# A change to a kernel

A Trainium2 kernel in raw Bass. Each change is traced through the code before it is run; then its result is given, and at the end why.

## The inputs

From the reference program:

~~~python
D_MODEL = 1024
BATCH = 1
SEQ = 256
DEPTH = 4
N_MIXERS = 3
HEAD_DIM = 64
RMS_EPS = 1e-6
NSA_HEADS = 16
NSA_GROUPS = 4
NSA_REP = NSA_HEADS // NSA_GROUPS
NSA_KV = NSA_GROUPS * HEAD_DIM
CMP_BLOCK = 32
CMP_STRIDE = 16
CMP_HIDDEN = 256
SLC_BLOCK = 64
SLC_TOPK = 16
WINDOW = 512
WIN_QBLOCK = 128
NSA_Q_CHUNK = 64
NSA_IN = NSA_HEADS * HEAD_DIM + 6 * NSA_KV + 3 * NSA_HEADS
NSA_SPLITS = [NSA_HEADS * HEAD_DIM + i * NSA_KV for i in range(7)]
MOBA_HEADS = 16
MOBA_BLOCK = 256
MOBA_TOPK = 3
MOBA_Q_CHUNK = 32
CONV_WIDTH = 3
D_FF = -(-8 * D_MODEL // (3 * 256)) * 256
DEPTH_2 = 2
MEM_LEN = 256
N_MIXERS_2 = 2
N_LAYERS_A = (DEPTH_2 + 1) // 2
N_LAYERS_B = DEPTH_2 // 2
MEM_HEADS = 4
MEM_HEAD_DIM = 128
MEM_W = MEM_HEADS * MEM_HEAD_DIM
CHUNK = 128
A_WIDTH = D_MODEL
A_GROUPS = 8
A_GROUP_DIM = A_WIDTH // A_GROUPS
MLA_HEADS = 8
Q_LORA = 512
KV_LORA = 256
NOPE_DIM = 128
ROPE_DIM = 64
V_DIM = 128
QK_DIM = NOPE_DIM + ROPE_DIM
ROPE_BASE = 10000.0
Q_BLOCK = 128
def setup_inputs(seed=0):
    out = dict(first_inputs(seed))
    for name, value in second_inputs(seed + 1).items():
        if name != "x":
            out[name + "_2"] = value
    return out
def setup_inputs(seed=0):
    import zlib
    import numpy as np
    out = dict(_drawn_inputs(seed))
    spreads = {}
    factors = {'mem_norm_g_2': 3.344,
     'mem_qn_g_2': 4.887,
     'mem_kn_g_2': 3.466,
     'a_ln_b_2': 2.711,
     'b_q_norm_g_2': 3.79,
     'b_qn_g_2': 3.256,
     'b_kn_g_2': 5.362,
     'moe_b_group_2': 3.065,
     'moe_b_expert_2': 3.12}
    for name, (base, spread) in spreads.items():
        noise = np.random.default_rng([zlib.crc32(name.encode()), seed]).standard_normal(out[name].shape)
        drawn = base * np.exp(spread * noise) if base else spread * noise
        out[name] = __import__('jax').numpy.asarray(drawn.astype(out[name].dtype))
    for name, factor in factors.items():
        out[name] = (out[name] * factor).astype(out[name].dtype)
    return out
~~~

## The kernel

This version passes the check below. Parts that the changes do not touch are left out, as marked.

~~~python
import math
from contextlib import ExitStack
import concourse.bass as bass
import numpy as np
from concourse import mybir
from concourse.alu_op_type import AluOpType as ALU
F32 = mybir.dt.float32
F32R = mybir.dt.float32r
BF16 = mybir.dt.bfloat16
I32 = mybir.dt.int32
ACT = mybir.ActivationFunctionType
AX = mybir.AxisListType.X
P = 128
T = 2
S = T * P
D = 1024
KD = D // P
PIECE = 2048
RING = 3
# ... lines 20 to 30 left out
MLA_H, NOPE, ROPE, VD = 8, 128, 64, 128
QK = NOPE + ROPE
N_GROUP, PER_GROUP = 4, 8
N_EXPERT = N_GROUP * PER_GROUP
WHOLE = 4
# ... lines 36 to 40 left out
class Tally:
    def __init__(self):
        self.piece = 0
        self.fill = 0
        self.at = 0
        self.readers = [[]] * 4
# ... lines 47 to 52 stand in the diff
        self.norm = 0
        self.heads = 0
        self.h = 0
        self.outputs = 0
        self.halves = False
        self.job = 0
        self.unit = 0
        self.tables = 0
        self.owed = 0
    def flip_reader(self, act_fill_read, dve_fill_read):
        self.turn += 1
        if self.turn % 2:
            self.act_f += 1
# ... lines 66 to 71 stand in the diff
        self.dve_z += 0 if gelu else 1
        self.chunk_free.append((self.act_z, self.dve_z))
def build(nc, a, out):
    ctx = ExitStack()
    with ctx:
# ... lines 77 to 90 left out
        xh = sb("xh", [P, 12, S], F32R)
        xl = sb("xl", [P, 12, S], F32R)
# ... lines 93 to 119 left out
        ah = xh[:, 8:10, :]
        al = xl[:, 8:10, :]
# ... lines 122 to 138 left out
        gT = sb("gT", [P, P])
# ... lines 140 to 146 left out
        wr = z[:, :, 2608:2608 + KD * 36].rearrange("p i (k n) -> p i k n", k=KD)
        wrhl = sb("wrhl", [P, 2, KD, 72], F32R)
        wrh, wrl = wrhl[:, :, :, 0:36], wrhl[:, :, :, 36:72]
# ... lines 150 to 221 left out
        cosb = sb("cosb", [P, T, ROPE // 2])
# ... lines 223 to 234 left out
        split_tail = sem("split_tail")
# ... lines 236 to 240 left out
        h_ready = sem("h_ready")
        output_ready = sem("output_ready")
        silu_done = sem("silu_done")
        gated = sem("gated")
        gatedT = sem("gatedT")
        gated_head = sem("gated_head")
# ... lines 247 to 261 left out
        small_loaded = sem("small_loaded")
# ... lines 263 to 269 left out
        router_heads = sem("router_heads")
        router_split = sem("router_split")
        angles_ready = sem("angles_ready")
        sines_ready = sem("sines_ready")
# ... lines 274 to 344 left out
            return x[:, 0:8, :].rearrange("p a b -> p (a b)")
        def over(ap, shape, *at):
# ... lines 347 to 352 stand in the diff
                j = i // 3
# ... lines 354 to 359 left out
                if i % 3 == 0:
# ... lines 361 to 370 left out
                    e["nsa_queries"](j)
# ... lines 372 to 378 stand in the diff
                    e["gemm_in"](a["moba_w_in"][0], 0, KD, [(2048, 512)], zdst)
# ... lines 380 to 382 left out
                    e["gemm_out"](a["moba_w_out"][0], KD, begun=0)
                else:
# ... lines 385 to 388 left out
                    e["gemm_in"](a["conv_w_in"][0], 0, KD, [(512, 512)], zdst, between=lambda: e["conv"](0))
                    e["gemm_out"](a["conv_w_out"][0], KD, first=8, between=lambda: e["conv"](1))
                e["prep"](h_src, KD, G_FFN + 8 * i, "h")
                e["stats"](lambda t: h[:, t, :], D)
                e["glu"](11, lambda u, w, k0: a[("ffn_w_gate", "ffn_w_up")[w]][i, k0 * P:(k0 + 4) * P, bass.ds(u * FF, FF)]
# ... lines 394 to 400 stand in the diff
            e["stats"](lambda t: h[:, t, :], D)
            e["final_norm"]()
            e["gemm_in"](a["w_mem_kv_2"], 0, KD, [(0, 512)], lambda t, c, w: z[:, t, 1536 + c:1536 + c + w], back=2)
            e["gemm_in"](a["w_mem_kv_2"], 0, KD, [(512, 512)], lambda t, c, w: mv[:, t, c - 512:c - 512 + w], back=2,
                         between=lambda: e["norm_memory_keys"]())
# ... lines 406 to 536 left out
        def flips_of_pairs(src, col, dst, n, first=0):
# ... lines 538 to 576 left out
        width_of = []
# ... lines 578 to 583 left out
        def plan_in(w, k0, K, chunks, dst, gelu=False, back=1, defer=False, between=None, pick=None, at={}):
# ... lines 585 to 595 left out
        nothing = lambda *x, **y: None
# ... lines 597 to 599 left out
        walk(plan | dict(gemm_in=plan_in, gemm_out=lambda w, K, **_: width_of.extend([PIECE] * (K // 2)),
                         glu=lambda units, *x, **_: width_of.extend([PIECE] * (3 * units)),
# ... lines 602 to 611 left out
        def _(sp):
            c = Tally()
            def load(n, dsts, srcs):
                wait(sp, tail_made, raw_last[n] + 1)
                for dst, src in zip(dsts, srcs):
                    sp.dma_start(dst, src).then_inc(piece_loaded[raw_slot[n]], 16)
            def gemm_in(w, k0, K, chunks, dst, gelu=False, back=1, defer=False, between=None, pick=None, at={}):
                kp = min(K, 4)
                m = kp // 2
                for c0, width in chunks:
                    for k in range(0, K, kp):
                        slot = raw_at(c.piece)[:, 0:kp * width].rearrange("p (k n) -> p k n", k=kp)
                        if pick:
                            slot = slot.rearrange("p k (n x) -> p k n x", x=P)
                            src = pick(w)[:, k:k + kp]
                        else:
                            src = w.rearrange("(k p) n -> p k n", p=P)[:, k:k + kp, c0:c0 + width]
                        load(c.piece, [slot[:, 0:m], slot[:, m:kp]], [src[:, 0:m], src[:, m:kp]])
                        c.piece += 1
            def gemm_out(w, K, first=0, between=None, begun=None):
                for k in range(0, K, 2):
                    slot = raw_at(c.piece).rearrange("p (k n) -> p k n", k=2)
                    load(c.piece, [slot[:, i, :] for i in range(2)],
# ... lines 635 to 641 stand in the diff
                        sp.dma_start(to[:, :, w, :], up(u, w, k0).rearrange("(k p) n -> p k n", p=P))\
                            .then_inc(piece_loaded[slot], 16)
                def down_piece(u, slot):
                    to = raw[:, slot, :].rearrange("p (k n) -> p k n", k=2)
                    for j in range(2):
                        sp.dma_start(to[:, j, :], down(u, j)).then_inc(piece_loaded[slot], 16)
                n = c.piece
                for i in range(2):
                    sp.wait_ge(tail_made, n + i - RING + 1)
                    gate_up_piece(0, 4 * i, (n + i) % RING)
                if loaded:
                    loaded()
                n += 2
                with sp.Fori(1, units) as u:
                    m = 3 * u + (n - 3)
                    sp.wait_ge(tail_made, m - RING + 1)
                    gate_up_piece(u, 0, n % RING)
                    sp.wait_ge(tail_made, m - RING + 2)
                    gate_up_piece(u, 4, (n + 1) % RING)
                    sp.wait_ge(tail_made, m - RING + 3)
                    down_piece(u - 1, (n + 2) % RING)
                n += 3 * (units - 1)
                sp.wait_ge(tail_made, n - RING + 1)
                down_piece(units - 1, n % RING)
                c.piece = n + 1
                c.h += 4
            def nsa_compress(j):
# ... lines 669 to 674 left out
                for name in ("nsa_cmp_k_w1", "nsa_cmp_v_w1"):
                    w = a[name][j].rearrange("(j p) n -> p j n", p=P)
                    for b in range(2):
                        slot = raw_at(c.piece).rearrange("p (k n) -> p k n", k=8)
# ... lines 679 to 708 left out
            def moe(i):
# ... lines 710 to 717 left out
                def down_piece(n):
                    to = raw_at(c.piece).rearrange("p (j n) -> p j n", j=2)
                    load(c.piece, [to[:, j, :] for j in range(2)],
                         [a["moe_w_down_2"][i, expert[n], j * P:(j + 1) * P, :] for j in range(2)])
                    c.piece += 1
# ... lines 723 to 738 left out
            wait(sp, h_ready, c.h)
# ... lines 740 to 742 left out
        def _(pe):
# ... lines 744 to 755 left out
            def four(blocks, m, free):
                for s, v in c.readers[c.at]:
                    pe.wait_ge(s, v)
                for q, b in enumerate(blocks):
                    ins = nc.tensor.transpose(bank[4 + c.at][0:m, q * P:(q + 1) * P], b, ident[:, :])
                ins.then_inc(fill_ready, 1)
                c.readers[c.at] = free
                c.fill += 1
                c.at = (c.at + 1) % 4
            def prep(src, K, gain, source, first=0):
# ... lines 766 to 771 left out
                    pe.wait_ge(dve_z_read, c.dve_z)
                elif source == "o":
# ... lines 774 to 785 stand in the diff
                nc.tensor.matmul(y, x0, cols(head), start=start, stop=False)
                nc.tensor.matmul(y, x0, cols(tail), start=False, stop=False)
                return nc.tensor.matmul(y, x1, cols(head), start=False, stop=stop)
# ... lines 789 to 793 left out
            def chunk_piece(k0, K, k, width, rows=range(4), at={}):
                kp = min(K, 4)
                pair = 2 * (c.chunk % 2)
                pe.wait_ge(tail_made, c.piece + 1)
                s = c.piece % RING
                for kk in rows[0:kp]:
# ... lines 800 to 807 stand in the diff
                                    xl[:, x, t * P:(t + 1) * P],
                                    lambda r: r[:, s, kk * width:(kk + 1) * width],
                                    k + kk == 0, k + kk == K - 1)
                if kk == kp - 1:
                    ins.then_inc(piece_used, 1)
                    c.piece += 1
            def gemm_in(w, k0, K, chunks, dst, gelu=False, back=1, defer=False, between=None, pick=None, at={}):
                for c0, width in chunks:
                    chunk_bank_free()
                    for k in range(0, K, min(K, 4)):
                        chunk_piece(k0, K, k, width, at=at)
                        if between and not k:
                            between()
                    c.chunk_read(gelu)
            def early_tiles(f, b, ready):
                for s, v in ready:
# ... lines 824 to 829 stand in the diff
                c.fill += 1
                c.split += 1
            def out_half(k, t, last, splits):
                pe.wait_ge(split_tail, c.split_base + splits)
# ... lines 834 to 848 left out
            def gemm_out(w, K, first=0, between=None, begun=None):
# ... lines 850 to 853 left out
                for k in range(0 if begun is None else 4, K, 2):
                    pe.wait_ge(split_tail, c.split_base + k // 2 + 1)
                    pe.wait_ge(tail_made, c.piece + 1)
                    s = c.piece % RING
                    final = k == K - 2
# ... lines 859 to 865 left out
                    for i, (kk, t, hf) in enumerate(order):
# ... lines 867 to 874 left out
                        if final and kk == 1 and i < 7:
# ... lines 876 to 878 left out
                    if between and not k:
# ... lines 880 to 889 stand in the diff
                                        lambda r: r[:, slot, kk * 512:(kk + 1) * 512], k0 + kk == 0, k0 + kk == KD - 1)
                    ins.then_inc(piece_used, 1)
                def flip(v):
                    for t in range(T):
                        pe.wait_ge(gated, 2 * v + (t + 1))
                        for j in range(2):
# ... lines 896 to 902 stand in the diff
                    for i, (j, t, hf) in enumerate(order):
                        x0, x1 = ah[:, j, t * P:(t + 1) * P], al[:, j, t * P:(t + 1) * P]
                        y = bank[2 * t + hf][:, :]
                        at = j * 1024 + hf * 512
                        nc.tensor.matmul(y, x0, head[:, slot, at:at + 512], start=first and j == 0,
                                         stop=False, skip_group_check=True)
                        nc.tensor.matmul(y, x0, tail[:, slot, at:at + 512], start=False,
                                         stop=False, skip_group_check=True)
                        ins = nc.tensor.matmul(y, x1, head[:, slot, at:at + 512], start=False,
# ... lines 912 to 925 stand in the diff
                    pe.wait_ge(tail_made, n + 1)
                    gate_up_piece(0, base % RING)
                    flip(u + (v0 - 1))
                    pe.wait_ge(tail_made, n + 2)
# ... lines 930 to 941 stand in the diff
                c.piece += 1
                c.unit += units
                c.h += 4
                c.halves = True
# ... lines 946 to 1192 left out
            def moe(i):
                v0, c0 = c.unit, c.piece
                y0 = 8 * i
# ... lines 1196 to 1202 stand in the diff
                def scores():
                    pe.wait_ge(router_copied, i + 1)
# ... lines 1205 to 1231 left out
                def gather(k):
                    pe.wait_ge(picked, i + 1)
                    pe.wait_ge(row_tails, T * (i + 1))
                    wait(pe, slot_tails, KD * i + k)
                    pe.wait_ge(slot_weights_copied, i + 1)
                    for t in range(T):
                        nc.tensor.matmul(bank[7][:, :], row_h[:, t, k, :], pick[:, t, :], start=(t == 0), stop=False)
                        ins = nc.tensor.matmul(bank[7][:, :], row_l[:, t, k, :], pick[:, t, :], start=False, stop=(t == T - 1))
                    ins.then_inc(slots_gathered, 1)
# ... lines 1241 to 1277 left out
                def flip(n):
                    if n < WHOLE:
                        pe.wait_ge(gated, 2 * v0 + jobs_before(n + 1))
                        for j in range(2):
                            for t in range(T):
                                ins = nc.tensor.transpose(bank[6][:, j * S + t * P:j * S + (t + 1) * P],
                                                          actb[:, t, j * P:(j + 1) * P], ident[:, :])
                        ins.then_inc(gatedT, 2)
                    else:
                        b = spot(n, 0)
                        pe.wait_ge(gated, 2 * v0 + jobs_before(n) + 1)
                        for j in range(2):
                            ins = nc.tensor.transpose(bank[6 + b][:, j * P:(j + 1) * P], actb[:, b, j * P:(j + 1) * P],
                                                      ident[:, :])
                        ins.then_inc(gatedT, 1)
                def down_piece(n, beside=None):
# ... lines 1294 to 1306 left out
                    for j in range(2):
                        for s in tiles_of(n):
                            b = spot(n, s)
                            x0, x1 = ah[:, j, b * P:(b + 1) * P], al[:, j, b * P:(b + 1) * P]
# ... lines 1311 to 1345 left out
                for n in range(1, N_EXPERT):
                    if n > 1:
                        pe.wait_ge(gated, 2 * v0 + jobs_before(n if n <= WHOLE else n - 1))
# ... lines 1349 to 1351 left out
                    if n in (2, 3):
                        gather(4 * (n - 2))
                    gate_up_piece(n, 1, {1: lambda: gather(4 * (n - 2) + 1)} if n in (2, 3) else {})
                    if n == 1:
                        weights_of_slots()
# ... lines 1357 to 1366 stand in the diff
                c.h += 4
                c.halves = True
# ... lines 1369 to 1371 left out
            walk(dict(setup=setup, late_setup=late_setup, last_setup=nothing, prep=prep, stats=stats, gemm_in=gemm_in, gemm_out=gemm_out, glu=glu,
                      load_memory=nothing, norm_memory_keys=norm_memory_keys, memory_keys=memory_keys, nsa_blocks=nsa_blocks,
# ... lines 1374 to 1380 left out
        def _(act):
            c = Tally()
            def make_head(n, width):
                act.wait_ge(piece_loaded[raw_slot[n]], 32 * raw_turn[n])
                wait(act, piece_used, n - RING + 1)
                nc.scalar.activation(head[:, n % RING, 0:width], raw_at(n)[:, 0:width], ACT.Copy).then_inc(head_made, 1)
# ... lines 1387 to 1398 left out
            def setup():
# ... lines 1400 to 1405 left out
                nc.scalar.activation(gT[:, 0:EARLY], bank[0][:, 0:EARLY], ACT.Copy).then_inc(gains_ready, 1)
                act.wait_ge(gains_ready, 1)
            def late_setup():
# ... lines 1409 to 1415 stand in the diff
                nc.scalar.activation(sinb[:, :, :], ang[:, 0, :, :], ACT.Sin)
                nc.scalar.activation(cosb[:, :, :], ang[:, 0, :, :], ACT.Sin, scale=0.5).then_inc(sines_ready, 1)
            def prep(src, K, gain, source, first=0):
                if not first:
# ... lines 1420 to 1435 stand in the diff
                    c.at = (c.at + 1) % 4
                    c.split += 1
# ... lines 1438 to 1440 left out
            def stats(src, width):
                wait(act, h_ready, c.h)
                for t in range(T):
                    n = T * c.norm + t
                    wait(act, squares, n - 1)
                    nc.scalar.activation(junk[:, t, 0:width], src(t), ACT.Square, accum_out=ss[:, n:n + 1]).then_inc(squares, 1)
                c.norm += 1
            def chunk_out(norm, chunk, dst, gelu):
# ... lines 1449 to 1452 left out
                for t in range(T if gelu else 1):
                    r = T * norm + t
                    y = dst(t, c0, width)
                    nc.scalar.activation(y, as_dst(bank[pair + t][:, 0:width], y), ACT.Gelu if gelu else ACT.Copy, scale=rstd[:, r:r + 1]).then_inc(act_z_read, 1)
# ... lines 1457 to 1480 left out
            def gemm_out(w, K, first=0, between=None, begun=None):
                for k in range(0 if begun is None else 2, K, 2):
                    step()
                    if between and k == (0 if begun is None else 2):
                        between()
# ... lines 1486 to 1492 stand in the diff
                    for t in range(T):
                        nc.scalar.activation(sil[:, t, :], bank[first + t][:, 0:FF], ACT.Silu,
                                             scale=rstd[:, r + t:r + t + 1]).then_inc(silu_done, 1)
                def gated_heads(v):
                    for t in range(T):
                        act.wait_ge(gatedT, 2 * v + (t + 1))
                        nc.scalar.activation(ah[:, :, t * P:(t + 1) * P],
                                             bank[6 + t][:, 0:2 * P].rearrange("p (j s) -> p j s", j=2),
                                             ACT.Copy).then_inc(gated_head, 1)
                def head_of(u, m):
                    act.wait_ge(piece_loaded[m % RING], 32 * u + 32 * (m // RING + 1))
                    act.wait_ge(piece_used, 3 * u + (m - RING + 1))
# ... lines 1505 to 1510 stand in the diff
                base = c.piece
                def unit(u, more):
                    m = base - 3
                    head_of(u, m + 2)
                    gated_heads(u + (v0 - 1))
                    head_of(u, m + 3)
                    act.wait_ge(piece_used, 3 * u + (m + 2))
                    silu(u)
                    if more:
                        head_of(u, m + 4)
                with act.Fori(1, units - 1) as u:
                    unit(u, True)
                unit(units - 1, base + 3 * (units - 1) + 1 < len(width_of))
                c.piece = base + 3 * (units - 1)
                gated_heads(v0 + units - 1)
                step()
                c.unit += units
                c.h += 4
            def flips(todo):
                for blocks, dst, m, scale in todo:
# ... lines 1531 to 1539 left out
            def attend(part, jobs, beside={}):
                units = units_of(jobs)
                for i in range(len(units) + 3):
# ... lines 1543 to 1557 left out
                    if 2 <= i < len(units) + 2:
# ... lines 1559 to 1561 left out
                        nc.scalar.activation(probsT_of(u)[:, 0:w], bank[4 + u % 2][:, 0:w], ACT.Copy).then_inc(probT_copied, 1)
# ... lines 1563 to 1719 left out
            def moe(i):
# ... lines 1721 to 1733 left out
                def gated_heads(n):
                    act.wait_ge(gatedT, 2 * v0 + jobs_before(n + 1))
                    if n < WHOLE:
                        nc.scalar.activation(ah[:, :, :], bank[6][:, :].rearrange("p (j s) -> p j s", j=2), ACT.Copy)\
                            .then_inc(gated_head, 2)
                    else:
                        b = spot(n, 0)
                        nc.scalar.activation(ah[:, :, b * P:(b + 1) * P],
                                             bank[6 + b][:, 0:2 * P].rearrange("p (j s) -> p j s", j=2),
                                             ACT.Copy).then_inc(gated_head, 1)
                def y_heads(s):
                    last = last_of(s)
# ... lines 1746 to 1750 left out
                nc.scalar.activation(lgT[0:72, :], bank[0][0:72, 0:S], ACT.Copy).then_inc(router_copied, 1)
# ... lines 1752 to 1771 left out
                for n in range(2, N_EXPERT):
# ... lines 1773 to 1787 left out
                    if n in (2, 3):
                        slot_head(4 * (n - 2) + 1)
# ... lines 1790 to 1802 stand in the diff
                c.unit += 18
                c.h += 4
            walk(dict(setup=setup, late_setup=late_setup, last_setup=last_setup, prep=prep, stats=stats, gemm_in=gemm_in, gemm_out=gemm_out, glu=glu,
                      load_memory=nothing, norm_memory_keys=norm_memory_keys, memory_keys=memory_keys, nsa_blocks=nsa_blocks,
# ... lines 1807 to 1813 left out
        def _(dve):
# ... lines 1815 to 1819 left out
            def link(ins):
                count(ins)
                dve.wait_ge(dve_step, steps[0])
            def make_tail(n, width):
                dve.wait_ge(head_made, n + 1)
                s = n % RING
                nc.vector.tensor_tensor(tail[:, s, 0:width], raw_at(n)[:, 0:width], head[:, s, 0:width].bitcast(F32),
                                        ALU.subtract).then_inc(tail_made, 1)
# ... lines 1828 to 1832 left out
            def deferred_step():
                n = c.piece + LOOKAHEAD - c.owed
                make_tail(n, width_of[n])
                c.owed -= 1
            def setup():
# ... lines 1838 to 1847 stand in the diff
                link(nc.vector.scalar_tensor_tensor(qkg[:, 2:3], gT[:, G_BQ:G_BQ + 1], float(QK) ** -0.5,
                                                    gT[:, G_BK:G_BK + 1], ALU.mult, ALU.mult))
                link(nc.vector.tensor_scalar(gqr[:, :], gqr[:, :], float(QK) ** -0.5 * float(HD) ** 0.5, None, ALU.mult))
                dve.wait_ge(consts_made, 2)
                posf = r1[:, 0, :]
                link(nc.vector.tensor_copy(posf, posi[:, :]))
                for t in range(T):
                    link(nc.vector.tensor_scalar(ang[:, 0, t, :], freq[:, :], r1[:, 0, t:t + 1], None, ALU.mult))
                magic = 1.5 * 2.0 ** 23
                link(nc.vector.tensor_scalar(ang[:, 1, :, :], ang[:, 0, :, :], 1.0 / (2 * math.pi), magic, ALU.mult, ALU.add))
                link(nc.vector.tensor_scalar(ang[:, 1, :, :], ang[:, 1, :, :], magic, None, ALU.subtract))
                part1 = 6.28125
                part2 = math.floor((2 * math.pi - part1) * 2 ** 22) / 2 ** 22
                part3 = 2 * math.pi - part1 - part2
                for part in (part1, part2, part3):
                    link(nc.vector.scalar_tensor_tensor(ang[:, 0, :, :], ang[:, 1, :, :], -part, ang[:, 0, :, :],
# ... lines 1864 to 1886 stand in the diff
                    c.at = (c.at + 1) % 4
                    c.split += 1
# ... lines 1889 to 1923 left out
            def add_residual():
                for hf in range(2):
                    for t in range(T):
# ... lines 1927 to 1932 left out
                        nc.vector.tensor_tensor(x, x, bank[2 * t + hf][:, :], ALU.add).then_inc(h_ready, 1)
                c.h += 4
            def early_tails(f, b):
                def run():
                    dve.wait_ge(split_head, c.split + 1)
                    nc.vector.tensor_tensor(xl[:, 2 * f:2 * f + 2, :], bank[b][:, :].rearrange("p (k s) -> p k s", k=2),
                                            xh[:, 2 * f:2 * f + 2, :].bitcast(F32), ALU.subtract).then_inc(split_tail, 1)
# ... lines 1940 to 1942 left out
            def gemm_out(w, K, first=0, between=None, begun=None):
                for k in range(0 if begun is None else 2, K, 2):
                    step()
# ... lines 1946 to 1952 stand in the diff
                    for t in range(T):
                        k = rstd[:, r + t:r + t + 1]
                        dve.wait_ge(silu_done, 2 * u + (2 * v0 + t + 1))
                        nc.vector.scalar_tensor_tensor(actb[:, t, :], bank[first + t][:, FF:2 * FF], k, sil[:, t, :],
                                                       ALU.mult, ALU.mult).then_inc(gated, 1)
                def gated_tails(v):
                    for t in range(T):
                        dve.wait_ge(gated_head, 2 * v + (t + 1))
                        x = ah[:, :, t * P:(t + 1) * P].bitcast(F32)
                        nc.vector.tensor_tensor(al[:, :, t * P:(t + 1) * P],
                                                bank[6 + t][:, 0:2 * P].rearrange("p (j s) -> p j s", j=2), x,
                                                ALU.subtract).then_inc(gated_tail, 1)
                def tail_of(u, m):
                    dve.wait_ge(head_made, 3 * u + (m + 1))
                    s = m % RING
# ... lines 1968 to 1989 stand in the diff
            def flips(todo):
# ... lines 1991 to 2308 left out
            def moe(i):
# ... lines 2310 to 2449 left out
                def gated_tails(n):
                    dve.wait_ge(gated_head, 2 * v0 + jobs_before(n + 1))
                    if n < WHOLE:
                        nc.vector.tensor_tensor(al[:, :, :], bank[6][:, :].rearrange("p (j s) -> p j s", j=2),
                                                ah[:, :, :].bitcast(F32), ALU.subtract).then_inc(gated_tail, 2)
                    else:
                        b = spot(n, 0)
                        x = ah[:, :, b * P:(b + 1) * P].bitcast(F32)
                        nc.vector.tensor_tensor(al[:, :, b * P:(b + 1) * P],
                                                bank[6 + b][:, 0:2 * P].rearrange("p (j s) -> p j s", j=2), x,
                                                ALU.subtract).then_inc(gated_tail, 1)
# ... lines 2461 to 2466 left out
                def y_tails(s):
                    for hf in range(2):
                        dve.wait_ge(y_head, 8 * i + 2 * s + hf + 1)
                        at = slice(hf * 512, (hf + 1) * 512)
                        nc.vector.tensor_tensor(rows_of(row_l, xl, s)[:, at], bank[2 * (s % 2) + hf][:, :],
                                                rows_of(row_h, xh, s)[:, at].bitcast(F32), ALU.subtract).then_inc(y_tail, 1)
# ... lines 2473 to 2493 left out
                for n in range(2, N_EXPERT):
# ... lines 2495 to 2506 left out
                        slot_tail(4 * (n - 2) + 1)
# ... lines 2508 to 2520 stand in the diff
                c.unit += 18
                for hf in range(2):
                    for t in range(T):
# ... lines 2524 to 2526 left out
                        nc.vector.tensor_tensor(x, x, acc(t, hf)[:, :], ALU.add).then_inc(h_ready, 1)
                c.h += 4
            walk(dict(setup=setup, late_setup=late_setup, last_setup=last_setup, prep=prep, stats=stats, gemm_in=gemm_in, gemm_out=gemm_out, glu=glu,
                      load_memory=nothing, norm_memory_keys=norm_memory_keys, memory_keys=memory_keys, nsa_blocks=nsa_blocks,
# ... lines 2531 to 2537 left out
        def _(pool):
            c = Tally()
            steps = [0]
            def link(ins):
                steps[0] += 1
                ins.then_inc(pool_step, 1)
                pool.wait_ge(pool_step, steps[0])
            def setup():
# ... lines 2546 to 2549 left out
                for i in range(2):
                    pool.dma_start(wr[:, i, :, 0:N_GROUP], a["moe_w_group_2"][i].rearrange("(k p) n -> p k n", p=P))\
                        .then_inc(small_loaded, 16)
                    pool.dma_start(wr[:, i, :, N_GROUP:36], a["moe_w_expert_2"][i].rearrange("(k p) n -> p k n", p=P))\
                        .then_inc(small_loaded, 16)
                    pool.dma_start(mbias[:, i, 0:N_GROUP], a["moe_b_group_2"][i:i + 1, :].broadcast_to([P, N_GROUP]))\
                        .then_inc(small_loaded, 16)
                    pool.dma_start(mbias[:, i, N_GROUP:36], a["moe_b_expert_2"][i:i + 1, :].broadcast_to([P, N_EXPERT]))\
                        .then_inc(small_loaded, 16)
                pool.dma_start(gN2[:, :, :], a["norm2_g_2"].rearrange("i (p k) -> p i k", k=KD)).then_inc(small_loaded, 16)
# ... lines 2560 to 2706 left out
~~~

## The check

Each version is built for the chip and then run in the instruction-level simulator with its race detector on. The run must end, and the outputs must be finite and agree with the reference within bounds. A version can fail by a data race, a semaphore race, a deadlock, NaN or inf, wrong values, a read of memory that it has not written, or a refusal by the build. The simulator fills memory that was never written with NaN and refuses most reads of bytes that still belong to an earlier tile.

## Change 1, to the kernel above

~~~diff
--- before.py
+++ after.py
@@ -47,6 +47,7 @@
         self.split = 0
         self.out_base = 0
         self.split_base = 0
+        self.single = False
         self.turn = self.act_f = self.dve_f = 0
         self.chunk = self.act_z = self.dve_z = 0
         self.chunk_free = []
@@ -66,6 +67,8 @@
             return "act", [(act_fill_read, self.act_f)]
         self.dve_f += 1
         return "dve", [(dve_fill_read, self.dve_f)]
+    def splits(self, k):
+        return self.split_base + k // 2 + (2 if self.single and k else 1)
     def chunk_read(self, gelu):
         self.chunk += 1
         self.act_z += 2 if gelu else 1
@@ -347,6 +350,10 @@
             for k in at:
                 ap = ap.unsqueeze(k)
             return ap.broadcast_to(shape)
+        def fills_of(K, gain, first):
+            if K == KD and gain is not None and not first:
+                return (0, 1), (1, 1), (2, 2), (4, 2), (6, 2)
+            return tuple((k, 2) for k in range(0, K, 2))
         def walk(e):
             e["setup"]()
             for i in range(4):
@@ -372,7 +379,7 @@
                     e["gemm_in"](w_in, 0, KD, [(2252, 356)], zdst, at={2: lambda: e["nsa_hidden"](j), 4: lambda: e["nsa_keys_values"](j)})
                     e["nsa"](j, w_in, (1894, 358), zdst)
                     e["prep"](lambda t, k: o_src(t, 6 + k), 2, None, "o", first=6)
-                    e["gemm_out"](a["nsa_w_out"][j], KD, begun=0, between=e["last_setup"] if i == 0 else None)
+                    e["gemm_out"](a["nsa_w_out"][j], KD, begun=0)
                 elif i == 1:
                     e["gemm_in"](a["moba_w_in"][0], 0, KD, [(512 * c, 512) for c in range(4)], zdst)
                     e["moba_flips"](0)
@@ -394,7 +401,7 @@
                          if not isinstance(u, int) else
                          a[("ffn_w_gate", "ffn_w_up")[w]][i, k0 * P:(k0 + 4) * P, u * FF:(u + 1) * FF],
                          lambda u, j: a["ffn_w_down"][i].rearrange("(u j p) n -> u j p n", j=2, p=P)[u, j],
-                         **({"loaded": e["load_memory"]} if i == 3 else {}))
+                         **({"loaded": e["load_memory"]} if i == 3 else {"between": e["last_setup"]} if i == 0 else {}))
             mem_src = lambda t, k: mem[:, t, k * P:(k + 1) * P]
             e["prep"](mem_src, KD, G_MEM, "mem")
             e["stats"](lambda t: mem[:, t, :], D)
@@ -635,7 +642,7 @@
                          [w[(k + i) * P:(k + i + 1) * P, :] for i in range(2)])
                     c.piece += 1
                 c.h += 4
-            def glu(units, up, down, loaded=None):
+            def glu(units, up, down, loaded=None, between=nothing):
                 def gate_up_piece(u, k0, slot):
                     to = raw[:, slot, :].rearrange("p (k g n) -> p k g n", k=4, g=2)
                     for w in range(2):
@@ -774,12 +781,13 @@
                     pe.wait_ge(o_ready, c.job)
                 if not first:
                     c.split_base = c.split
+                    c.single = K == KD and gain is not None
                     c.at = 0
-                for f in range(K // 2):
+                for k0, n in fills_of(K, gain, first):
                     if source == "h":
-                        pe.wait_ge(h_ready, c.h - (2 if f < 2 and c.halves else 0))
+                        pe.wait_ge(h_ready, c.h - (2 if k0 < 4 and c.halves else 0))
                     c.split += 1
-                    four([src(t, k) for k in (2 * f, 2 * f + 1) for t in range(T)], P, [(split_tail, c.split)])
+                    four([src(t, k) for k in range(k0, k0 + n) for t in range(T)], P, [(split_tail, c.split)])
             def stats(src, width):
                 c.norm += 1
             def three(y, x0, x1, cols, start, stop):
@@ -800,8 +808,8 @@
                     if k + kk in at:
                         at[k + kk]()
                     x = k0 + k + kk
-                    if x % 2 == 0:
-                        pe.wait_ge(split_tail, c.split_base + x // 2 + 1)
+                    if x % 2 == 0 or c.single and x == 1:
+                        pe.wait_ge(split_tail, c.splits(x))
                     x = x % 12
                     for t in range(T):
                         ins = three(bank[pair + t][:, 0:width], xh[:, x, t * P:(t + 1) * P],
@@ -824,6 +832,7 @@
                     pe.wait_ge(s, v)
                 if f == 0:
                     c.split_base = c.split
+                    c.single = False
                 for q, (k, t) in enumerate([(k, t) for k in (2 * f, 2 * f + 1) for t in range(T)]):
                     ins = nc.tensor.transpose(bank[b][:, q * P:(q + 1) * P], o[:, t, k * P:(k + 1) * P], ident[:, :])
                 ins.then_inc(fill_ready, 1)
@@ -880,10 +889,12 @@
                         between()
                 c.h += 4
                 c.halves = True
-            def glu(units, up, down, loaded=None):
+            def glu(units, up, down, loaded=None, between=nothing):
                 v0 = c.unit
                 def gate_up_piece(k0, slot, first=4):
                     for kk in range(4):
+                        if first == 2 and (kk % 2 == 0 or k0 + kk == 1):
+                            pe.wait_ge(split_tail, c.splits(k0 + kk))
                         for t in range(T):
                             ins = three(bank[first + t][:, :], xh[:, k0 + kk, t * P:(t + 1) * P],
                                         xl[:, k0 + kk, t * P:(t + 1) * P],
@@ -896,7 +907,7 @@
                             ins = nc.tensor.transpose(bank[6 + t][:, j * P:(j + 1) * P],
                                                       actb[:, t, j * P:(j + 1) * P], ident[:, :])
                         ins.then_inc(gatedT, 1)
-                def down_piece(slot, first, final):
+                def down_piece(slot, first, final, beside=None):
                     order = [(j, t, hf) for j in range(2) for t in range(T) for hf in range(2)]
                     if final:
                         order = [(j, t, hf) for hf in range(2) for t in range(T) for j in range(2)]
@@ -912,14 +923,15 @@
                                                stop=final and j == 1, skip_group_check=True)
                         if final and j == 1 and i < 7:
                             ins.then_inc(output_ready, 1)
+                        if beside and i == 3:
+                            beside()
                     ins.then_inc(piece_used, 1)
                 for i in range(2):
-                    pe.wait_ge(split_tail, c.split_base + 2 * i + 2)
                     pe.wait_ge(tail_made, c.piece + 1)
                     gate_up_piece(4 * i, c.piece % RING, 2)
                     c.piece += 1
                 base = c.piece
-                def unit(u, first):
+                def unit(u, first, beside=None):
                     n = 3 * u + (base - 3)
                     if not first:
                         pe.wait_ge(gated, 2 * u + 2 * v0)
@@ -930,12 +942,15 @@
                     gate_up_piece(4, (base + 1) % RING)
                     pe.wait_ge(gated_tail, 2 * u + 2 * v0)
                     pe.wait_ge(tail_made, n + 3)
-                    down_piece((base + 2) % RING, first, False)
+                    down_piece((base + 2) % RING, first, False, beside)
+                def flip_last():
+                    pe.wait_ge(gated, 2 * (v0 + units))
+                    flip(v0 + units - 1)
                 unit(1, True)
-                with pe.Fori(2, units) as u:
+                with pe.Fori(2, units - 1) as u:
                     unit(u, False)
+                unit(units - 1, False, flip_last)
                 c.piece = base + 3 * (units - 1)
-                flip(v0 + units - 1)
                 pe.wait_ge(gated_tail, 2 * (v0 + units))
                 pe.wait_ge(tail_made, c.piece + 1)
                 down_piece(c.piece % RING, False, True)
@@ -1196,7 +1211,7 @@
                 def logits():
                     pe.wait_ge(router_split, 1)
                     for k in range(KD):
-                        pe.wait_ge(split_tail, c.split_base + k // 2 + 1)
+                        pe.wait_ge(split_tail, c.splits(k))
                         nc.tensor.matmul(bank[0][0:72, 0:S], wrhl[:, i, k, :], xh[:, k, :], start=(k == 0), stop=False)
                         ins = nc.tensor.matmul(bank[0][0:72, 0:S], wrhl[:, i, k, :], xl[:, k, :], start=False, stop=(k == KD - 1))
                     ins.then_inc(router_sums, 1)
@@ -1357,10 +1372,10 @@
                     if n == last_of(0) - 2:
                         turn_pick()
                     if n > 1:
-                        down_piece(n - 1, (lambda: gather(4 * (n - 2) + 2)) if n in (2, 3) else None)
+                        down_piece(n - 1, (lambda: gather(4 * (n - 2) + 2)) if n in (2, 3) else
+                                   (lambda: flip(n)) if n == N_EXPERT - 1 else None)
                     if n == 3:
                         gather(7)
-                flip(N_EXPERT - 1)
                 down_piece(N_EXPERT - 1)
                 scatter()
                 c.unit += 18
@@ -1409,7 +1424,7 @@
                 act.wait_ge(gains_banked, 2)
                 nc.scalar.activation(gT[:, EARLY:124], bank[7][:, EARLY:124], ACT.Copy)
                 nc.scalar.activation(rT[:, 0:88], bank[7][:, 128:216], ACT.Copy).then_inc(gains_ready, 1)
-            def last_setup():
+            def last_setup(n):
                 act.wait_ge(small_loaded, 16 * 13)
                 nc.scalar.activation(wrh, wr[:, :, :, :], ACT.Copy).then_inc(router_heads, 1)
                 act.wait_ge(angles_ready, 1)
@@ -1420,16 +1435,17 @@
                     c.at = 0
                 if first == 12:
                     act.wait_ge(piece_used, c.piece)
-                for f in range(first // 2 % 6, first // 2 % 6 + K // 2):
+                for k0, n in fills_of(K, gain, first):
                     b = bank[4 + c.at]
+                    x = (first + k0) % 12
                     act.wait_ge(fill_ready, c.fill + 1)
                     if gain is None:
-                        ins = nc.scalar.activation(xh[:, 2 * f:2 * f + 2, :], b[:, :].rearrange("p (k s) -> p k s", k=2),
+                        ins = nc.scalar.activation(xh[:, x:x + 2, :], b[:, :].rearrange("p (k s) -> p k s", k=2),
                                                    ACT.Copy)
                     else:
-                        for i in range(2):
-                            g = gain + (2 * f - first) % 12 + i
-                            ins = nc.scalar.activation(xh[:, 2 * f + i, :], b[:, i * S:(i + 1) * S], ACT.Copy,
+                        for i in range(n):
+                            g = gain + k0 + i
+                            ins = nc.scalar.activation(xh[:, x + i, :], b[:, i * S:(i + 1) * S], ACT.Copy,
                                                        scale=gT[:, g:g + 1])
                     ins.then_inc(split_head, 1)
                     c.fill += 1
@@ -1486,7 +1502,7 @@
                 c.h += 4
             def final_norm():
                 c.h += 2
-            def glu(units, up, down, loaded=None):
+            def glu(units, up, down, loaded=None, between=nothing):
                 v0 = c.unit
                 r = T * (c.norm - 1)
                 def silu(u, first=4):
@@ -1505,6 +1521,7 @@
                     nc.scalar.activation(head[:, m % RING, :], raw[:, m % RING, :], ACT.Copy).then_inc(head_made, 1)
                 step()
                 step()
+                between(1)
                 act.wait_ge(rstd_ready, c.norm)
                 act.wait_ge(piece_used, c.piece)
                 silu(0, 2)
@@ -1790,13 +1807,14 @@
                     elif n == WHOLE:
                         act.wait_ge(slot_weights_copied, i + 1)
                     silu(n)
+                    if n == N_EXPERT - 1:
+                        gated_heads(n)
                     if c0 + 3 * n + 3 < len(width_of):
                         make_head(c0 + 3 * n + 3, width_of[c0 + 3 * n + 3])
                     if n in (2, 3):
                         slot_head(4 * (n - 2) + 2)
                     if n == 3:
                         slot_head(7)
-                gated_heads(N_EXPERT - 1)
                 c.piece = c0 + 3 * N_EXPERT - 1
                 step()
                 y_heads(3)
@@ -1838,10 +1856,16 @@
                 dve.wait_ge(gains_ready, 1)
             def late_setup():
                 dve.wait_ge(gains_ready, 2)
-            def last_setup():
-                dve.wait_ge(router_heads, 1)
-                nc.vector.tensor_tensor(wrl, wr[:, :, :, :], wrh.bitcast(F32), ALU.subtract)\
-                    .then_inc(router_split, 1)
+            def last_setup(n):
+                if n:
+                    dve.wait_ge(sines_ready, 1)
+                    link(nc.vector.tensor_tensor(cosb[:, :, :], cosb[:, :, :], cosb[:, :, :], ALU.mult))
+                    link(nc.vector.tensor_scalar(cosb[:, :, :], cosb[:, :, :], -2.0, 1.0, ALU.mult, ALU.add))
+                    dve.wait_ge(router_heads, 1)
+                    nc.vector.tensor_tensor(wrl, wr[:, :, :, :], wrh.bitcast(F32), ALU.subtract)\
+                        .then_inc(router_split, 1)
+                    return
+                dve.wait_ge(small_loaded, 16 * 13)
                 for i in range(2):
                     link(nc.vector.scalar_tensor_tensor(qkg[:, i:i + 1], gT[:, G_MQ + i:G_MQ + i + 1], float(MEM_D) ** -0.5,
                                                         gT[:, G_MK + i:G_MK + i + 1], ALU.mult, ALU.mult))
@@ -1864,23 +1888,21 @@
                                                         ALU.mult, ALU.add))
                 nc.vector.tensor_scalar(ang[:, 0, :, :], ang[:, 0, :, :], 3.1415925, -3.1415925, ALU.min, ALU.max)\
                     .then_inc(angles_ready, 1)
-                dve.wait_ge(sines_ready, 1)
-                link(nc.vector.tensor_tensor(cosb[:, :, :], cosb[:, :, :], cosb[:, :, :], ALU.mult))
-                link(nc.vector.tensor_scalar(cosb[:, :, :], cosb[:, :, :], -2.0, 1.0, ALU.mult, ALU.add))
             def prep(src, K, gain, source, first=0):
                 if not first:
                     c.at = 0
-                for f in range(first // 2 % 6, first // 2 % 6 + K // 2):
+                for k0, n in fills_of(K, gain, first):
                     b = bank[4 + c.at]
+                    x = (first + k0) % 12
                     dve.wait_ge(split_head, c.split + 1)
                     if gain is None:
-                        ins = nc.vector.tensor_tensor(xl[:, 2 * f:2 * f + 2, :], b[:, :].rearrange("p (k s) -> p k s", k=2),
-                                                      xh[:, 2 * f:2 * f + 2, :].bitcast(F32), ALU.subtract)
+                        ins = nc.vector.tensor_tensor(xl[:, x:x + 2, :], b[:, :].rearrange("p (k s) -> p k s", k=2),
+                                                      xh[:, x:x + 2, :].bitcast(F32), ALU.subtract)
                     else:
-                        for i in range(2):
-                            g = gain + (2 * f - first) % 12 + i
-                            ins = nc.vector.scalar_tensor_tensor(xl[:, 2 * f + i, :], b[:, i * S:(i + 1) * S],
-                                                                 gT[:, g:g + 1], xh[:, 2 * f + i, :].bitcast(F32),
+                        for i in range(n):
+                            g = gain + k0 + i
+                            ins = nc.vector.scalar_tensor_tensor(xl[:, x + i, :], b[:, i * S:(i + 1) * S],
+                                                                 gT[:, g:g + 1], xh[:, x + i, :].bitcast(F32),
                                                                  ALU.mult, ALU.subtract)
                     ins.then_inc(split_tail, 1)
                     c.fill += 1
@@ -1946,7 +1968,7 @@
                     if between and k == (0 if begun is None else 2):
                         between()
                 add_residual()
-            def glu(units, up, down, loaded=None):
+            def glu(units, up, down, loaded=None, between=nothing):
                 v0 = c.unit
                 r = T * (c.norm - 1)
                 def gate_unit(u, first=4):
@@ -1968,22 +1990,25 @@
                     nc.vector.tensor_tensor(tail[:, s, :], raw[:, s, :], head[:, s, :].bitcast(F32), ALU.subtract)\
                         .then_inc(tail_made, 1)
                 step()
+                between(0)
                 step()
+                between(1)
                 gate_unit(0, 2)
                 base = c.piece
-                def unit(u, more):
+                def unit(u, last):
                     m = base - 3
                     tail_of(u, m + 2)
                     gated_tails(u + (v0 - 1))
                     tail_of(u, m + 3)
                     gate_unit(u)
-                    if more:
+                    if last:
+                        gated_tails(u + v0)
+                    if not last or base + 3 * (units - 1) + 1 < len(width_of):
                         tail_of(u, m + 4)
                 with dve.Fori(1, units - 1) as u:
-                    unit(u, True)
-                unit(units - 1, base + 3 * (units - 1) + 1 < len(width_of))
+                    unit(u, False)
+                unit(units - 1, True)
                 c.piece = base + 3 * (units - 1)
-                gated_tails(v0 + units - 1)
                 step()
                 c.unit += units
                 add_residual()
@@ -2508,13 +2533,14 @@
                     elif n == WHOLE:
                         dve.wait_ge(slot_weights_copied, i + 1)
                     gate_jobs(n)
+                    if n == N_EXPERT - 1:
+                        gated_tails(n)
                     if c0 + 3 * n + 3 < len(width_of):
                         make_tail(c0 + 3 * n + 3, width_of[c0 + 3 * n + 3])
                     if n in (2, 3):
                         slot_tail(4 * (n - 2) + 2)
                     if n == 3:
                         slot_tail(7)
-                gated_tails(N_EXPERT - 1)
                 c.piece = c0 + 3 * N_EXPERT - 1
                 step()
                 y_tails(3)
~~~

### Trace

1. Hunks in order, without judgement.
- `Tally` gains `single` and `splits(k)`, and `fills_of` cuts a gained 8-block `prep` into five fills. This touches `split_head`, `split_tail`, `fill_ready`, `xh`, `xl` and banks 4 to 7.
- `last_setup` moves from layer 0's `gemm_out` to layer 0's `glu`, and the DVE part is cut into `n=0` and `n=1`. This touches `small_loaded`, `router_heads`, `angles_ready`, `sines_ready`, `cosb`, `ang`, `wr` and `wrhl`.
- PE waits on `split_tail` move into `chunk_piece`, `gate_up_piece` and `logits`.
- PE `glu` puts the last unit's `flip` inside the previous `down_piece`, after `i == 3`. This touches `gated`, `gatedT`, banks 6 and 7, `ah` and `al`.
- PE `moe` puts the flip of expert 31 into `down_piece(30)`.
- ACT and DVE `moe` move the last `gated_heads` and `gated_tails` before the next piece's head and tail.
- DVE `glu` moves the last `gated_tails` before `tail_of(u, m + 4)`. ACT `glu` keeps its order apart from `between(1)`.

2. Do the five fills match the waits? The fills are (0,1), (1,1), (2,2), (4,2), (6,2), so `split_tail` reaches base+1 to base+5. `splits(0)` gives base+1, `splits(1)` gives base+0+2, `splits(2)` gives base+3, `splits(4)` gives base+4 and `splits(6)` gives base+5. All agree, and an odd block of a pair rides on its even block's wait. Block 1 has its own wait through `c.single and x == 1`.

3. Banks of the fills: 4, 5, 6, 7, then 4 again. The fifth fill meets `pe.wait_ge(s, v)` with the first fill's `(split_tail, c.split)`, which is incremented by the DVE after it reads the bank. A one-block fill writes two transposes into columns 0:256, and the readers take `b[:, 0:S]` with `n = 1`, so no unwritten columns are read. For `first != 0` the old tuple is used, and `x = (first + k0) % 12` gives the old `2 * f`.

4. `gate_up_piece(.., 2)` in `glu` writes banks 2 and 3 and now waits per block: kk=0, 1, 2 in the first piece, and blocks 4 and 6 in the second. Unit 1 then writes banks 4 and 5. PE has already passed `splits(6)` = base+5, after which every fill bank has been read. This is ordered.

5. `last_setup` in `glu`. DVE runs `step()`, `between(0)`, `step()`, `between(1)`. ACT runs two steps, then `between(1)`, which raises `router_heads` after `small_loaded` and waits on `angles_ready`. The DVE raises `angles_ready` in `between(0)` after waits on `small_loaded`, `consts_made` and its own `dve_step` only. The DVE's `between(1)` waits on `sines_ready` and `router_heads`, both issued by ACT without need of a later DVE step in the printed lines. No cycle appears. `wr` starts at column 2608 of `z`, and layer 0's input width is 1024+1536+48 = 2608, so layer 0 stays below it. The other layers' `glu` calls get `nothing`, which takes any arguments.

6. Now the last units of `glu`, with units = 11 as the call gives. Before, `flip(v0 + 10)` came after `unit(10)`, so after the whole `down_piece` that consumes unit 9's activations. Now `unit(10, False, flip_last)` calls `down_piece(.., beside)`. With `final` false the order is j, then t, then hf:
- i=0..3 use j=0, (t,hf) = (0,0), (0,1), (1,0), (1,1).
- i=4..7 use j=1 with the same four.

Each trip reads `x0, x1 = ah[:, j, t * P:(t + 1) * P], al[:, j, ...]`. After i=3 `flip_last` waits for `gated` ≥ 2(v0+11), transposes unit 10's `actb` into banks 6 and 7 and increments `gatedT` per t. The reads of `ah[:, 1, ..]` and `al[:, 1, ..]` for unit 9 are still to be issued.

7. Can the flip overwrite bank 6 or 7 too early? PE has passed `gated_tail` ≥ 2·10 + 2·v0, so the DVE has finished reading those banks for unit 9. That part is ordered.

8. What holds ACT back from `ah`? Its `gated_heads(v0 + 10)` executes, per t, `act.wait_ge(gatedT, 2 * v + (t + 1))`, then writes `ah[:, :, t * P:(t + 1) * P]`, both j. For t=0 the wait is met by the increment on the flip's second transpose. PE's i=4 and i=5, which read `ah[:, 1, 0:128]`, come after that increment in PE's stream. Starting and completing in order within PE does not help: the signal belongs to an earlier instruction than these reads, and engines run independently unless a semaphore joins them.

9. Is there an earlier ACT wait that covers the down piece? In `unit(10)` the highest waits on `piece_used` are:
- explicit: 3u + m + 2 with m = base-3, so base+29;
- `head_of(u, m + 4)`: 3u + (m+4-3+1) = 30 + base - 1 = base+29.

Unit 10's gate/up pieces are indices base+27 and base+28, so their completion makes the count base+29. The down piece of unit 9 is index base+29, and its completion makes base+30. Both waits are one short of it. `piece_loaded` for piece m+4 depends on tails being made, which the DVE does without waiting on this down piece. `step()`, which comes later, is after `gated_heads` and cannot order it. In the loop's earlier trips the flip stood at the head of the next unit, after the whole down piece, and that placement supplied the missing order.

10. The DVE has the same gap: `gated_tails(u + v0)` waits only on `gated_head` and writes `al[:, :, ..]`, while PE's i=4..7 read `al[:, 1, ..]`. Nothing in PE's remaining stream is awaited.

11. Could `ah` be double-buffered? `ah = xh[:, 8:10, :]` is one pair of blocks of width S, and each `glu` unit uses all of it (two j, both t). There is no alternate half, so the write lands on the bytes being read.

12. Could waits form a hang first? PE stops in `flip_last` for the DVE's `gate_unit(10)`, which needs unit 10's gate/up products (already issued) and ACT's `silu(10)`. ACT's wait of base+29 is met. The DVE's moved `gated_tails` precedes `tail_of(u, m + 4)`, while ACT makes that head beforehand without needing the tail. PE's final down piece needs tail m+3, made earlier. No cycle.

13. In `moe` the late flip writes only half `b = spot(31, 0)` of `ah`, while `down_piece(30)` reads `spot(30, s)`. The definition of `spot` is left out, so nothing is settled there. The `glu` of layer 0 runs earlier.

14. Weighing: the split counts, fill banks and setup order close. The unordered pair in the last-unit path, ACT writing `ah[:, 1, 0:256]` and DVE writing `al[:, 1, 0:256]` against PE's i=4..7 reads, exists on every schedule and first arises in layer 0's `glu`. Values could also go wrong, but the race detector should meet the conflict first. The forecast is a data race.

Verdict before the run: it fails with a data race (chance of passing: 5 in 100).

### Result

The version failed with a data race.

~~~text
RaceCondition: Single-core race (core 0)
WRITE(xh) without proper synchronization with prior op READ(xh) which is PE instruction #1693, but this WRITE is only synchronized with PE instructions through #1686.
Prior Instruction I-4065 :  PE Matmult out=[dt.float32@bank1_set:[[512, 128], [1, 512]]] in=[dt.float32r@tail_set+1536:[[6144, 128], [1, 512]], dt.float32r@xh_set+2304:[[3072, 128], [1, 128]]] start_tensor_calc=False stop_tensor_calc=False tile_size=(128, 128) tile_position=(0, 0) 
Current Instruction I-13332 : ACT Activation wait:S[gatedT]>=21 out=[dt.float32r@xh_set+2048:[[3072, 128], [256, 2], [1, 128]]] in=[dt.float32@bank6_set:[[512, 128], [1, 256]], 0, 1, 0] func=ActivationFunctionType.Copy  update:S[gated_head]++1
~~~

## Trying a fix

Steps 8 and 9 found this. `gatedT>=21` orders ACT only through transpose #1686, while #1693 is the trip i=5 product reading `ah[:, 1, 0:128]` (`xh` offset 2304). ACT needs `piece_used` at base+30; DVE then follows through `gated_head`, and PE keeps its early flip.

~~~diff
--- before.py
+++ after.py
@@ -1540,4 +1540,5 @@
                 unit(units - 1, base + 3 * (units - 1) + 1 < len(width_of))
                 c.piece = base + 3 * (units - 1)
+                act.wait_ge(piece_used, c.piece)
                 gated_heads(v0 + units - 1)
                 step()
~~~

`c.piece` is base+30 there, so the count covers unit 9's whole down piece before ACT writes `ah`; the DVE write of `al` follows `gated_head`. PE finishes that piece after `flip_last` without waiting for ACT's new heads, so no cycle arises. What remains is a fault this one hid: the storage used by the moved `last_setup`, and `spot` in `moe`, whose two halves likely alternate. Those left-out lines are the main risk. Chance of passing: 82 in 100.

The patched version passed the check.

The pass confirms that the wait for the down piece closes the conflict, with no hang; the patched version was not run on a chip. The patch cures the fault. It gives up the overlap of the last heads and tails with trips i=4..7, and keeps PE's early `flip_last`. The try's sentence "What remains is a fault this one hid" named only a risk: the check found no further fault. Its remarks on `spot` and on the storage of `last_setup` guess at left-out lines, and no run tested the `moe` hunks alone.

## Why change 1 failed

The rule is in the Trainium skill's architecture page: engines run in parallel, ordered only by semaphores, and unsynchronised access to the same memory is a real hazard. Before the change the last `flip` followed the whole `down_piece`, so its signal itself supplied the order that ACT and, through ACT, the DVE relied on. A chip could overwrite operands still to be read (not run).

The trace in hindsight. The forecast was right, by the right cause. Steps 6, 8 and 9 decided it, and they hold when recounted; the message's count fits v0=0, layer 0's `glu`.

Two details are false. Step 1 says that PE's `split_tail` waits move into `chunk_piece` and `logits`; both had such waits before, and only their counts change (`chunk_piece` also gains one for block 1), while the waits of `glu` move into `gate_up_piece`. The other is in step 13: "the late flip writes only half `b = spot(31, 0)` of `ah`". `flip` writes `bank[6 + b]`; `gated_heads(n)` writes `ah`. That step rests on `spot`, left out; the patched version keeps the `moe` move and passes. The end of step 9 is also inexact: in the loop `flip` comes after the next unit's first `gate_up_piece`, not at its head; it still follows the whole down piece, so the conclusion stands.

The DVE pair on `al` in step 10 is not in the message. The patched version orders it too, since `gated_head` is now raised after the down piece. Step 12's absence of a hang is borne out by that pass, with the added wait in place.

To carry over. When a producer's signal is moved into the middle of a loop that still reads the old contents of a single buffer, check what else orders the consumer's overwrite after the remaining reads, and recount each other wait against the index of the instruction that ends them.
